# A change to a kernel

A Trainium2 kernel in raw Bass. Each change is traced through the code before it is run; then its result is given, and at the end why.

## The inputs

From the reference program:

~~~python
D_MODEL = 1024
BATCH = 1
SEQ = 512
DEPTH = 2
HEAD_DIM = 64
DIFF_HEADS = 4
DIFF_QK_W = DIFF_HEADS * 2 * HEAD_DIM
DIFF_V_W = DIFF_HEADS * 2 * HEAD_DIM
DIL_HEADS = 8
DIL_W = DIL_HEADS * HEAD_DIM
DIL_PATTERNS = ((128, 1), (512, 4), (2048, 16))
HGRN_HEADS = 4
HGRN_DK = 128
HGRN_DV = 128
HGRN_K_W = HGRN_HEADS * HGRN_DK
HGRN_V_W = HGRN_HEADS * HGRN_DV
HGRN_CHUNK = 64
N_BRANCH = 3
D_FF = 2816
Q_BLOCK = 128
NORM_EPS = 1e-6
N_ALIBI = DIFF_HEADS + DIL_HEADS
ALIBI_A_IDX = (0, 3, 6, 9)
ALIBI_B_IDX = (1, 2, 4, 5, 7, 8, 10, 11)
IN_SIZES = (DIFF_QK_W, DIFF_QK_W, DIFF_V_W, DIL_W, DIL_W, DIL_W,
            HGRN_K_W, HGRN_K_W, HGRN_K_W, HGRN_V_W, HGRN_V_W, N_BRANCH * D_MODEL)
D_IN = sum(IN_SIZES)
kernel_name = "hybrid_diffattn_dilated_hgrn2_gated_encoder"
_drawn_inputs = setup_inputs
def setup_inputs(seed: int = 0) -> dict:
    key = jax.random.key(seed)
    ks = jax.random.split(key, 24)
    f32 = jnp.float32
    dense = lambda k, shape, fan_in: jax.random.normal(k, shape, f32) * fan_in ** -0.5
    gain = lambda k, shape: 1.0 + 0.02 * jax.random.normal(k, shape, f32)
    return {
        "x": jax.random.normal(ks[0], (BATCH, SEQ, D_MODEL), f32),
        "ffn1_norm": gain(ks[1], (DEPTH, D_MODEL)),
        "ffn1_w_gate": dense(ks[2], (DEPTH, D_MODEL, D_FF), D_MODEL),
        "ffn1_w_up": dense(ks[3], (DEPTH, D_MODEL, D_FF), D_MODEL),
        "ffn1_w_down": dense(ks[4], (DEPTH, D_FF, D_MODEL), D_FF),
        "mix_norm": gain(ks[5], (DEPTH, D_MODEL)),
        "w_in": dense(ks[6], (DEPTH, D_MODEL, D_IN), D_MODEL),
        "diff_lambda_q1": 0.1 * jax.random.normal(ks[7], (DEPTH, HEAD_DIM), f32),
        "diff_lambda_k1": 0.1 * jax.random.normal(ks[8], (DEPTH, HEAD_DIM), f32),
        "diff_lambda_q2": 0.1 * jax.random.normal(ks[9], (DEPTH, HEAD_DIM), f32),
        "diff_lambda_k2": 0.1 * jax.random.normal(ks[10], (DEPTH, HEAD_DIM), f32),
        "diff_subln": gain(ks[11], (DEPTH, 2 * HEAD_DIM)),
        "hgrn_lower_bounds": 0.1 * jax.random.normal(ks[12], (DEPTH, HGRN_K_W), f32),
        "hgrn_norm": gain(ks[13], (DEPTH, HGRN_DV)),
        "w_branch_a": dense(ks[14], (DEPTH, DIFF_V_W, D_MODEL), DIFF_V_W),
        "w_branch_b": dense(ks[15], (DEPTH, DIL_W, D_MODEL), DIL_W),
        "w_branch_c": dense(ks[16], (DEPTH, HGRN_V_W, D_MODEL), HGRN_V_W),
        "w_out": dense(ks[17], (DEPTH, D_MODEL, D_MODEL), D_MODEL),
        "ffn2_norm": gain(ks[18], (DEPTH, D_MODEL)),
        "ffn2_w_gate": dense(ks[19], (DEPTH, D_MODEL, D_FF), D_MODEL),
        "ffn2_w_up": dense(ks[20], (DEPTH, D_MODEL, D_FF), D_MODEL),
        "ffn2_w_down": dense(ks[21], (DEPTH, D_FF, D_MODEL), D_FF),
        "final_norm": gain(ks[22], (D_MODEL,)),
    }
def setup_inputs(seed=0):
    import zlib
    import numpy as np
    out = dict(_drawn_inputs(seed))
    spreads = {}
    factors = {'ffn1_norm': 3.486,
     'diff_lambda_q2': 5.358,
     'diff_subln': 17.19,
     'hgrn_norm': 22.664,
     'ffn2_norm': 5.394,
     'final_norm': 7.98,
     'hgrn_lower_bounds': 3.149}
    for name, (base, spread) in spreads.items():
        noise = np.random.default_rng([zlib.crc32(name.encode()), seed]).standard_normal(out[name].shape)
        drawn = base * np.exp(spread * noise) if base else spread * noise
        out[name] = __import__('jax').numpy.asarray(drawn.astype(out[name].dtype))
    for name, factor in factors.items():
        out[name] = (out[name] * factor).astype(out[name].dtype)
    return out
~~~

## The kernel

This version passes the check below. Parts that the changes do not touch are left out, as marked.

~~~python
import concourse.bass as bass
from concourse import mybir
import numpy as np
F32 = mybir.dt.float32
F32R = mybir.dt.float32r
U8 = mybir.dt.uint8
BF16 = mybir.dt.bfloat16
ALU = mybir.AluOpType
ACT = mybir.ActivationFunctionType
AX = mybir.AxisListType
DEPTH, D, SEQ, DFF = 2, 1024, 512, 2816
P = 128
KD = D // P
KF = DFF // P
TT_ = SEQ // P
HALF = KF // 2
BRK = 512 // P
MB = KD + BRK
# ... lines 19 to 22 left out
LEVELS = (32, 16, 8, 4, 2, 1)
# ... lines 24 to 27 left out
GU = (0, 136)
DN = (44, 180)
C_P1 = 60
C_P2 = 68
C_P3 = 96
C_P4 = 112
C_P5 = 120
C_P6 = 128
CH = 196
G_FFN1, G_MIX, G_FFN2, G_SUB, G_HG, LB, OMLB, NLAM, NPAR = 0, 8, 16, 24, 25, 26, 30, 34, 36
def build(nc, xT, wgu, wdn, wproj, wmerge, wout, gains, final_g, lb_raw, lam_in, ident_c, masks_c,
# ... lines 39 to 41 left out
    with ctx:
        def at(name, words, offset, dt=F32):
            return nc.alloc_sbuf_tensor_at(name, [P, words], dt, offset=BASE + offset)
        def tiles(t, n=SEQ):
            return t[:, :].rearrange("p (a n) -> p a n", n=n)
        KB = 1024
        raw = tiles(at("raw", 4 * SLOT, 0), SLOT)
        w_hi = tiles(at("w_hi", 2 * SLOT, 24 * KB, F32R), SLOT)
        w_lo = tiles(at("w_lo", 2 * SLOT, 36 * KB, F32R), SLOT)
        x_hi = tiles(at("x_hi", KD * SEQ, 48 * KB, F32R))
        x_lo = tiles(at("x_lo", KD * SEQ, 64 * KB, F32R))
        HB = 80 * KB
        h = tiles(at("h", KD * SEQ, HB))
        ZB = 96 * KB
        zs = lambda s: ZB + 2 * KB * s
        z = tiles(at("z", 52 * SEQ, ZB))
        CB = zs(52)
        SB = CB + 6 * KB
        mask_f = tiles(at("mask_f", len(LEVELS) * P, zs(40)), P)
        act_hi = tiles(at("act_hi", KF * SEQ, zs(0), F32R))
# ... lines 62 to 68 stand in the diff
        ya_hi = tiles(at("ya_hi", 4 * SEQ, zs(0), F32R))
        ya_lo = tiles(at("ya_lo", 4 * SEQ, zs(5), F32R))
        yc_hi = tiles(at("yc_hi", 4 * SEQ, zs(10), F32R))
        yc_lo = tiles(at("yc_lo", 4 * SEQ, zs(15), F32R))
        yb_hi = tiles(at("yb_hi", 4 * SEQ, zs(24), F32R))
        yb_lo = tiles(at("yb_lo", 4 * SEQ, zs(28), F32R))
        merged = tiles(at("merged", KD * SEQ, zs(44)))
        m_hi = tiles(at("m_hi", KD * SEQ, zs(32), F32R))
        m_lo = tiles(at("m_lo", KD * SEQ, zs(0), F32R))
        o_f = at("o_f", SEQ, zs(20))
        o_sq = at("o_sq", SEQ, zs(21))
        gate_t = at("gate_t", SEQ, zs(22))
        gated = at("gated", SEQ, zs(23))
        S = at("S", 8 * SEQ, HB)[:, :].rearrange("p (m t n) -> p m t n", m=2, n=SEQ)
        pT_a = tiles(at("pT_a", 4 * SEQ, HB + 8 * KB))
        pT_b = [tiles(at(f"pT_b{m}", 4 * SEQ, zs(10 + 5 * m))) for m in range(2)]
        bias = tiles(at("bias", 2 * UW, SB), UW)
        q_hi = at("q_hi", SEQ, SB + 7 * KB, F32R)
        k_hi = at("k_hi", SEQ, SB + 9 * KB, F32R)
        q_lo = {"a": at("q_lo_a", SEQ, SB + 4 * UW, F32R), "b": at("q_lo_b", SEQ, zs(20), F32R)}
        k_lo = {"a": at("k_lo_a", SEQ, zs(23), F32R), "b": at("k_lo_b", SEQ, zs(21), F32R)}
        v_st = at("v_st", SEQ, SB + 11 * KB)
        v_tok = at("v_tok", SEQ, SB + 13 * KB)
        nf = tiles(at("nf", 2 * SEQ, HB))
        kk = tiles(at("kk", 2 * SEQ, HB + 4 * KB))
        ln1 = tiles(at("ln1", 2 * SEQ, HB + 8 * KB))
        gg = tiles(at("gg", 2 * SEQ, HB + 12 * KB))
        xy = [nf, ln1]
        run = tiles(at("run", 2 * SEQ, zs(36)))
        qk64 = tiles(at("qk64", 4 * SEQ, zs(38)))
        k_sum = at("k_sum", SEQ, zs(42))
        og_t = at("og_t", SEQ, zs(43))
        qkl = [tiles(at(f"qkl{b}", 2 * SEQ, zs(44 + 2 * b))) for b in range(2)]
        q_far = tiles(at("q_far", 6 * P, zs(48)), P)
        hq = at("hq", SEQ, zs(50))
        hi_st = at("hi_st", SEQ, zs(51))
        AT_ = at("AT", 5 * SEQ, SB)
        AT = tiles(AT_)
        ATd = tiles(AT_, SEQ + P)[:, :, 0:P]
# ... lines 108 to 111 left out
        ones = at("ones", P, CB + 512)
        masks = tiles(at("masks", len(LEVELS) * SEQ, CB + 1 * KB, U8))
        run_mask = at("run_mask", SEQ, CB + 4 * KB, BF16)
        par2 = at("par2", DEPTH * NPAR, CB + 5 * KB)
        small = at("small", 160, CB + 5 * KB + 320)
        par = small[:, 0:36]
        ms, rt, rs = small[:, 36:40], small[:, 40:44], small[:, 44:48]
        neg_max, p_sum, p_rs, p_c2 = small[:, 48:56], small[:, 56:64], small[:, 64:72], small[:, 72:76]
        lb_h = small[:, 76:78]
        warm = small[:, 78:79]
        tot, ttot = small[:, 80:96], small[:, 96:104]
        fin_g = small[:, 104:112]
# ... lines 124 to 130 stand in the diff
            hg_rt hg_rc hg_bc hg_out out_ready gate_ready m_ready""".split()
        sem = {n: ctx.enter_context(nc.semaphore(n)) for n in names}
        x_in = [ctx.enter_context(nc.semaphore(f"x_in{q}")) for q in range(4)]
        raw_in = [ctx.enter_context(nc.semaphore(f"raw_in{s}")) for s in range(4)]
        att = {b: {n: ctx.enter_context(nc.semaphore(f"{n}_{b}")) for n in
                   "tbl stage qk_split vt vtok sc ttr exp pd tr pt pv osq st ms rt rc bc out".split()} for b in "ab"}
        X = type("Sems", (), sem)
        def loaded(l, base, i, c):
            return ((l * (CH // 4) + i) + ((base + c) // 4 + 1)) * 16
        block = ctx.enter_context(nc.Block())
        @block.sync
        def _(sp):
            for q in range(4):
                sp.dma_start(h[:, 2 * q:2 * q + 2, :], xT.rearrange("(k p) n -> p k n", p=P)[:, 2 * q:2 * q + 2, :])\
                    .then_inc(x_in[q], 16)
            def chunk(l, base, i, c, src, row, words):
                n = l * CH + (base + c) + i * 4
# ... lines 148 to 150 left out
            def ffn(l, s):
                with sp.Fori(0, KF // 2) as i:
                    for c in range(4):
                        chunk(l, GU[s], i, c, wgu, l * 88 + i * 4 + (44 * s + c), D)
                with sp.Fori(0, KD // 2) as i:
                    for c in range(4):
                        chunk(l, DN[s], i, c, wdn, l * 32 + i * 4 + (16 * s + c), HALF * P)
            with sp.Fori(0, DEPTH) as l:
                ffn(l, 0)
                with sp.Fori(0, 9) as i:
                    for c in range(4):
                        chunk(l, C_P1, i, c, wproj, l * 44 + i * 4 + c, D)
                with sp.Fori(0, 4) as i:
                    chunk(l, C_P3, i, 0, wproj, l * 44 + i * 2 + 36, D)
                    chunk(l, C_P3, i, 1, wmerge, l * 24 + i * 2, SLOT)
                    chunk(l, C_P3, i, 2, wproj, l * 44 + i * 2 + 37, D)
                    chunk(l, C_P3, i, 3, wmerge, l * 24 + i * 2 + 1, SLOT)
                with sp.Fori(0, 4) as i:
                    for c in range(4):
                        chunk(l, C_P4, i, c, wmerge, l * 24 + i * 4 + (8 + c), SLOT)
                with sp.Fori(0, 2) as i:
                    for c in range(4):
                        chunk(l, C_P6, i, c, wout, l * 8 + i * 4 + c, D)
                ffn(l, 1)
            for k in range(KD):
                sp.wait_ge(X.out_ready, k + 1)
                sp.dma_start(out[k * P:(k + 1) * P, :], h_out[:, k, :]).then_inc(X.out_done, 16)
            sp.wait_ge(X.out_done, 16 * KD)
        @block.gpsimd
        def _(pool):
            pool.sem_inc(X.lo_done, 4)
            def split(l, base, i, c, words):
                n = l * CH + (base + c) + i * 4
                pool.wait_ge(raw_in[c], loaded(l, base, i, c))
                pool.wait_ge(X.chunk_done, n + 1)
                pool.nop(nofuse=True)
                w, hi, lo = raw[:, c, 0:words], w_hi[:, c % 2, 0:words], w_lo[:, c % 2, 0:words]
# ... lines 188 to 205 stand in the diff
                with pool.Fori(0, 4) as i:
                    for c in range(4):
                        split(l, C_P4, i, c, SLOT)
                with pool.Fori(0, 2) as i:
                    for c in range(4):
                        split(l, C_P6, i, c, D)
                ffn(l, 1)
        @block.tensor
        def _(pe):
            pe.sem_inc(X.chunk_done, 2)
            for b in "ab":
                pe.sem_inc(att[b]["sc"], 1)
            mm = nc.tensor.matmul
            def block_products(dst, c, blocks, xh, xl, start, stop):
                for b, k in blocks:
                    w1, w2 = w_hi[:, c % 2, b * P:(b + 1) * P], w_lo[:, c % 2, b * P:(b + 1) * P]
                    first, last = start and b == blocks[0][0], stop and b == blocks[-1][0]
                    mm(dst[:, :], w1, xh(k), start=first, stop=False)
                    mm(dst[:, :], w1, xl(k), start=False, stop=False)
                    m = mm(dst[:, :], w2, xh(k), start=False, stop=last)
                return m
            def weights(l, base, i, c, lag):
                n = l * CH + (base + c) + i * 4
                pe.wait_ge(X.lo_done, n + 5)
                if lag:
                    pe.wait_ge(X.prod_taken, n + 5 - lag)
            def phase_start(l, base):
                pe.wait_ge(X.prod_taken, l * CH + base + 4)
                pe.nop(nofuse=True)
            xh, xl = (lambda k: x_hi[:, k, :]), (lambda k: x_lo[:, k, :])
            def product(l, base, i, c, dst, lag=4):
                weights(l, base, i, c, lag)
                block_products(dst, c, [(k, k) for k in range(KD)], xh, xl, True, True)\
                    .then_inc(X.chunk_done, 1)
# ... lines 240 to 246 stand in the diff
                weights(l, base, i, c, 2)
                block_products(dst, c, [(k, k) for k in range(KD)], xh, xl, True, True)
            def branch_product(c, dst, yh, yl):
                block_products(dst, c, [(KD + k, k) for k in range(BRK)],
                               lambda k: yh[:, k, :], lambda k: yl[:, k, :], True, True)\
                    .then_inc(X.chunk_done, 1)
            def token_sums(sq, dst):
                for t in range(TT_):
                    m = mm(dst[:, t:t + 1], sq[:, t * P:(t + 1) * P], ones[:, 0:1], start=True, stop=True)
                return m
            def spread(dst):
                for t in range(TT_):
                    m = mm(dst[:, t * P:(t + 1) * P], rs[:, t:t + 1].broadcast_to([P, P]), ident[:, :],
                           start=True, stop=True)
                return m
            def norm(nu):
                pe.wait_ge(X.sq_added, nu * KD + KD)
                token_sums(sq_sum, bank[7]).then_inc(X.n_stat, 1)
                pe.wait_ge(X.n_rc, nu + 1)
                spread(bank[6]).then_inc(X.n_bc, 1)
            def ffn(l, s):
                phase_start(l, GU[s])
# ... lines 269 to 275 stand in the diff
                    for c in range(4):
                        weights(l, DN[s], i, c, 0 if c % 2 else 4)
                        pe.wait_ge(X.act_ready, l * 44 + (22 * s + (HALF, KF)[c % 2]))
                        block_products(bank[c - c % 2], c, [(k, (c % 2) * HALF + k) for k in range(HALF)],
# ... lines 280 to 285 left out
            def scores(b, u):
# ... lines 287 to 291 left out
                for g in range(8):
# ... lines 293 to 296 left out
                    q = slice(t * P, (t + 1) * P)
                    dst = bank[4 + g % 2][:, :]
                    mm(dst, q_hi[r, q], k_hi[r, :], start=True, stop=False)
                    mm(dst, q_hi[r, q], k_lo[b][r, :], start=False, stop=False)
# ... lines 301 to 313 stand in the diff
                def level(u, n, lhs, rhs):
                    pe.wait_ge(X.lev_taken, u * 8 + (n + 1))
                    b = bank[4 + n % 2]
                    for t in range(TT_):
                        m = mm(b[:, sl(t)], lhs[:, sl(t)], rhs[:, sl(t)], start=True, stop=True)
                    m.then_inc(X.lev_mm, 1)
                def head(i, last):
# ... lines 321 to 326 left out
                    for t in range(TT_):
                        a, b = slice(t * P, t * P + CS), slice(t * P + CS, (t + 1) * P)
                        mm(bank[5][0:CS, b], qk64[:, 2, a], qk64[:, 0, b], start=True, stop=True)
                        m = mm(bank[5][CS:P, a], qk64[:, 3, b], qk64[:, 1, a], start=True, stop=True)
# ... lines 331 to 336 left out
                    for a in range(4):
                        if a >= 2:
                            pe.wait_ge(X.od_taken, u * 4 + (a - 1))
                        for b in range(4):
                            if a != b:
                                rhs = q_far[:, far[a, b], :] if (a, b) in far else qk64[:, int(a > b), sl(b)]
                                m = mm(bank[6 + a % 2][:, sl(b)], qk64[:, 2 + int(a > b), sl(a)], rhs,
# ... lines 344 to 347 left out
                    for j in range(len(LEVELS)):
# ... lines 349 to 354 left out
                    for a in range(4):
                        m = mm(bank[6][:, :], i_tok[:, sl(a)], AT[:, a, :], start=(a == 0), stop=(a == 3))
# ... lines 357 to 362 left out
                        product(l, C_P2, i * 2, c, bank[c % 4])
                    pe.wait_ge(X.hg_rc, u + 1)
                    spread(bank[7]).then_inc(X.hg_bc, 1)
                with pe.Fori(0, 3) as i:
# ... lines 367 to 373 stand in the diff
                    scores("a", u)
                    gate_product(l, C_P3, i, 1, bank[2])
                    pe.wait_ge(X.hg_out, l * 4 + 4 + 1)
                    branch_product(1, bank[3], yc_hi, yc_lo)
                    pe.wait_ge(A["vtok"], u + 1)
                    for t in range(TT_):
# ... lines 380 to 383 left out
                    product(l, C_P3, i, 2, bank[1], lag=2)
                    pe.wait_ge(A["pt"], u * 4 + 4)
                    for k in range(TT_):
                        m = mm(bank[4][:, :], v_tok[:, k * P:(k + 1) * P], pT_a[:, k, :],
                               start=(k == 0), stop=(k == TT_ - 1))
                    m.then_inc(A["pv"], 1)
                    gate_product(l, C_P3, i, 3, bank[2])
                    pe.wait_ge(A["osq"], u + 1)
                    token_sums(o_sq, bank[5]).then_inc(A["st"], 1)
                    branch_product(3, bank[3], yc_hi, yc_lo)
# ... lines 394 to 400 stand in the diff
                        gate_product(l, C_P4, i, 2 * r, bank[0])
                        scores("b", u)
                        pe.wait_ge(A["out"], l * 4 + 4 + 1)
                        branch_product(2 * r, bank[1], ya_hi, ya_lo)
                        gate_product(l, C_P4, i, 2 * r + 1, bank[2])
# ... lines 406 to 413 left out
                        for m_ in range(2):
                            pe.wait_ge(B["pt"], u * 8 + 4 * (m_ + 1))
                            for k in range(TT_):
                                m = mm(bank[4][64 * m_:64 * m_ + 64, :],
# ... lines 418 to 433 stand in the diff
                                               lambda k: m_lo[:, k, :], k == 0, k == KD - 1)
                        m.then_inc(X.chunk_done, 1)
                norm(l * 3 + 2)
                ffn(l, 1)
            norm(DEPTH * 3)
        @block.scalar
        def _(act):
            A_ = nc.scalar.activation
            act.dma_start(par2[:, :].rearrange("p (l c) -> p l c", l=DEPTH)[:, :, 0:26], gains[:, :, :])\
                .then_inc(X.par_in, 16)
            act.dma_start(lbr, lb_raw[:, :]).then_inc(X.par_in, 16)
            act.dma_start(lamp[0:64, 0:8], lam_in[:, :]).then_inc(X.par_in, 16)
# ... lines 446 to 469 stand in the diff
                        n = l * CH + (GU[s] + 2 * v) + i * 4
                        act.wait_ge(X.chunk_done, n + 3)
                        act.wait_ge(X.prod_taken, n + 2)
                        A_(silu_g[:, v, :], bank[2 * v][:, :], ACT.Silu).then_inc(X.silu_done, 1)
            def take(l, base, i, c, slot):
                n = l * CH + (base + c) + i * 4
                act.wait_ge(X.chunk_done, n + 3)
                act.nop(nofuse=True)
                A_(z[:, bass.ds(slot, 1), :].rearrange("p a n -> p (a n)"), bank[c % 4][:, :], ACT.Copy)\
                    .then_inc(X.prod_taken, 1)
            def gate(l, base, i, c, b, count):
                n = l * CH + (base + c) + i * 4
                act.wait_ge(X.chunk_done, n + 3)
                act.wait_ge(X.gate_done, count + 1)
                A_(gate_t[:, :], bank[b][:, :], ACT.Tanh, scale=0.5).then_inc(X.gate_ready, 1)
            def stage(dst, slot):
                return A_(dst[:, :], z[:, bass.ds(slot, 1), :].rearrange("p a n -> p (a n)"), ACT.Copy)
            def attention_in(a, u, tables, qkv):
# ... lines 488 to 492 left out
                act.nop(nofuse=True)
# ... lines 494 to 497 left out
                A_(v_tok[:, :], bank[6][:, :], ACT.Copy).then_inc(a["vtok"], 1)
                for g in range(8):
                    act.wait_ge(a["ttr"], u * 8 + (g + 1) + 1)
                    A_(S[:, g // 4, g % 4, :], S[:, g // 4, g % 4, :], ACT.Exp, bias=neg_max[:, g:g + 1],
                       scale=-1.0, accum_out=p_sum[:, g:g + 1]).then_inc(a["exp"], 1)
            def p_columns(a, u, n, g, dst):
                t = g % 4
# ... lines 505 to 517 stand in the diff
                    A_(xy[j % 2][:, :, :], xy[j % 2][:, :, :], ACT.Exp).then_inc(X.lv_exp, 1)
                def head_start(i, u, taken):
                    act.wait_ge(X.prod_taken, taken)
                    act.wait_ge(X.lv_mul, u * 6 + 1)
                    act.nop(nofuse=True)
                    stage(hq, i + 10)
                    stage(hi_st, i + 15)
                    act.drain().then_inc(X.hg_stage, 1)
                    act.wait_ge(X.hg_nf, u + 1)
                    A_(kk[:, :, :], nf[:, :, :], ACT.Exp)
                    act.drain()
# ... lines 529 to 537 stand in the diff
                    act.drain().then_inc(X.hg_e, 1)
                    lv(u, 0)
                    lv(u, 1)
                def head(i, last):
                    u = l * 4 + i
                    act.wait_ge(X.hg_it, u + 1)
                    A_(i_tok[:, :], bank[6][:, :], ACT.Copy).then_inc(X.hg_itok, 1)
                    take(l, C_P2, i * 2, 0, i + 1)
                    for a in range(4):
# ... lines 547 to 549 left out
                        for lo_, hi_ in ((0, a), (a + 1, 4)):
                            if hi_ > lo_:
                                A_(AT[:, a, lo_ * P:hi_ * P], bank[6 + a % 2][:, lo_ * P:hi_ * P], ACT.Copy)
# ... lines 553 to 561 left out
                    act.nop(nofuse=True)
                    A_(og_t[:, :], z[:, bass.ds(i + 20, 1), :].rearrange("p a n -> p (a n)"), ACT.Tanh, scale=0.5)\
# ... lines 564 to 568 left out
                    A_(ho_sq[:, :], bank[6][:, :], ACT.Square)
                    A_(ho_f[:, :], bank[6][:, :], ACT.Copy)
                    act.drain().then_inc(X.hg_sq, 1)
                    if not last:
                        head_exps(u + 1)
                        take(l, C_P2, i * 2, 5, i + 25)
                    act.wait_ge(X.hg_ms, u + 1)
                    A_(rt, ms, ACT.Sqrt).then_inc(X.hg_rt, 1)
# ... lines 577 to 581 left out
                for c in range(4):
                    take(l, C_P1, 0, c, 5 * c)
                head_start(0, l * 4, l * CH + (C_P1 + 4 + 4))
                for c in range(4, 6):
                    take(l, C_P1, 0, c, 20 + 4 * (c - 4))
                head_exps(l * 4)
                for c in range(6, 8):
                    take(l, C_P1, 0, c, 20 + 4 * (c - 4))
                with act.Fori(0, 3) as i:
# ... lines 591 to 594 left out
                act.wait_ge(X.prod_taken, l * CH + (C_P3 + 4))
                act.nop(nofuse=True)
                with act.Fori(0, 4) as i:
                    u = l * 4 + i
                    attention_in(A, u, [i], (i + 24, i + 28, i + 32))
                    gate(l, C_P3, i, 1, 2, l * 24 + i * 2)
                    act.wait_ge(A["pd"], u * 4 + 4)
                    for t in range(TT_):
                        p_columns(A, u, 4, t, pT_a)
                    act.wait_ge(A["pv"], u + 1)
                    A_(o_sq[:, :], bank[4][:, :], ACT.Square)
                    A_(o_f[:, :], bank[4][:, :], ACT.Copy)
                    act.drain().then_inc(A["osq"], 1)
                    act.wait_ge(A["ms"], u + 1)
                    A_(rt, ms, ACT.Sqrt).then_inc(A["rt"], 1)
                    gate(l, C_P3, i, 3, 2, l * 24 + i * 2 + 1)
                B = att["b"]
                act.wait_ge(A["out"], l * 4 + 4 + 1)
                act.wait_ge(X.prod_taken, l * CH + (C_P4 + 4))
                act.nop(nofuse=True)
                with act.Fori(0, 2) as i:
                    for r in range(2):
# ... lines 617 to 620 left out
                        gate(l, C_P4, i, 2 * r, 0, l * 24 + i * 4 + (8 + 2 * r))
                        for g in range(8):
                            p_columns(B, u, 8, g, pT_b[g // 4])
                        gate(l, C_P4, i, 2 * r + 1, 2, l * 24 + i * 4 + (9 + 2 * r))
                act.wait_ge(B["out"], l * 4 + 4 + 1)
                act.wait_ge(X.h_saved, l * 16 + 16)
                act.dma_start(h[:, :, :], h_save.rearrange("(k p) n -> p k n", p=P)).then_inc(X.h_back, 16)
# ... lines 628 to 637 stand in the diff
            dve.sem_inc(X.prod_taken, 4)
            dve.sem_inc(X.lev_taken, 2)
            for s in (X.hg_out, X.lv_mul, X.gate_done, att["a"]["ttr"], att["a"]["out"], att["b"]["ttr"], att["b"]["out"]):
# ... lines 641 to 646 stand in the diff
            dve.drain().then_inc(X.pre_lam, 1)
            V.memset(run_mask[:, :].rearrange("p (c t) -> p c t", t=CS)[:, :, 0:1], 0.0)
            V.tensor_tensor(lbt[:, 8:12], lbr[:, 0:4], lbr[:, 4:8], ALU.max)
            dve.drain()
# ... lines 651 to 656 stand in the diff
            dve.drain()
            V.reciprocal(lbt[:, 8:12], lbt[:, 8:12])
            dve.drain()
            for l in range(DEPTH):
# ... lines 661 to 664 left out
                else:
                    V.tensor_tensor(par2[:, p0 + LB:p0 + LB + 4], lbt[:, 4:8], lbt[:, 8:12], ALU.mult)
                V.tensor_scalar(par2[:, p0 + NLAM:p0 + NLAM + 1], lamp[:, 16 + l:17 + l], -lam_init, None, ALU.add)
# ... lines 668 to 672 left out
            for l in range(DEPTH):
                p0 = l * NPAR
                V.tensor_scalar(par2[:, p0 + OMLB:p0 + OMLB + 4], par2[:, p0 + LB:p0 + LB + 4],
                                -1.0, 1.0, ALU.mult, ALU.add)
# ... lines 677 to 698 stand in the diff
                dve.wait_ge(rt_in, nu + 1)
                V.reciprocal(rs, rt).then_inc(done_rc, 1)
            def norm(nu, g0):
                inverse_rms(D, bank[7], X.n_ms, X.n_rt, X.n_rc, nu, X.n_stat)
# ... lines 703 to 713 stand in the diff
                with dve.Fori(0, KF // 2) as i:
                    for v in range(2):
                        n = l * CH + (GU[s] + 2 * v + 1) + i * 4
                        f = i * 2 + v
# ... lines 718 to 725 left out
                        V.tensor_tensor(lo, act_f[:, v, :], hi.bitcast(F32), ALU.subtract)
                        dve.drain().then_inc(X.act_ready, 1)
                V.memset(sq_sum[:, :], 0.0)
                dve.drain()
                with dve.Fori(0, KD // 2) as i:
                    for v in range(2):
# ... lines 732 to 734 left out
                        V.scalar_tensor_tensor(hj, bank[2 * v][:, :], 0.5, hj, ALU.mult, ALU.add)\
                            .then_inc(X.h_upd, 1)
                        dve.drain().then_inc(X.prod_taken, 2)
                        add_square(v, l * 24 + i * 2 + (8 + 16 * s + v))
            def take(l, base, i, c, b, slot):
                n = l * CH + (base + c) + i * 4
                dve.wait_ge(X.chunk_done, n + 3)
                dve.nop(nofuse=True)
                V.tensor_copy(z[:, bass.ds(slot, 1), :].rearrange("p a n -> p (a n)"), bank[b][:, :])\
                    .then_inc(X.prod_taken, 1)
            def gated_sum(l, base, i, c, b, count, j, how):
                dve.wait_ge(X.gate_ready, count + 1)
                dve.wait_ge(X.chunk_done, l * CH + (base + c + 3) + i * 4)
                mj = merged[:, bass.ds(j, 1), :].rearrange("p a n -> p (a n)")
                dst = mj if how == "first" else gated[:, :]
                V.scalar_tensor_tensor(dst, gate_t[:, :], 1.0, bank[b][:, :], ALU.add, ALU.mult)
                dve.drain().then_inc(X.prod_taken, 1)
                if how == "first":
                    dve.sem_inc(X.gate_done, 1)
                    return
                V.tensor_tensor(mj if how == "more" else gated[:, :], gated[:, :], mj, ALU.add)
                dve.drain().then_inc(X.gate_done, 1)
                if how == "last":
                    mh = m_hi[:, bass.ds(j, 1), :].rearrange("p a n -> p (a n)")
                    ml = m_lo[:, bass.ds(j, 1), :].rearrange("p a n -> p (a n)")
                    V.tensor_scalar(mh, gated[:, :], 0.5, None, ALU.mult)
                    dve.drain()
                    V.scalar_tensor_tensor(ml, gated[:, :], 0.5, mh.bitcast(F32), ALU.mult, ALU.subtract)
                    dve.drain().then_inc(X.m_ready, 1)
            def row_max(b, u, tables, slots):
                a = att[b]
                dve.wait_ge(a["stage"], u + 1)
                dve.nop(nofuse=True)
                V.tensor_tensor(q_lo[b][:, :], tile_of(z, slots[0]), q_hi[:, :].bitcast(F32), ALU.subtract)
                V.tensor_tensor(k_lo[b][:, :], tile_of(z, slots[1]), k_hi[:, :].bitcast(F32), ALU.subtract)
                dve.drain().then_inc(a["qk_split"], 1)
                dve.wait_ge(a["tbl"], (u + 1) * (16 * tables))
                for g in range(8):
                    m, t = divmod(g, 4)
                    dve.wait_ge(a["sc"], u * 8 + (g + 1) + 1)
                    dve.nop(nofuse=True)
                    V.tensor_tensor_reduce(out=S[:, m, t, :], in0=bank[4 + g % 2][:, :],
                                           in1=bias[:, m if tables == 2 else 0, 384 - t * P:384 - t * P + SEQ],
                                           scale=-SCALE, scalar=3.0e38, op0=ALU.add, op1=ALU.min,
# ... lines 779 to 783 left out
            def split(hi, lo, src):
                V.tensor_copy(hi, src)
                dve.drain()
                V.tensor_tensor(lo, src, hi.bitcast(F32), ALU.subtract)
            tile_of = lambda t, j: t[:, bass.ds(j, 1), :].rearrange("p a n -> p (a n)")
            with dve.Fori(0, DEPTH) as l:
                V.tensor_copy(par, par2[:, bass.ds(l * NPAR, NPAR)])
                dve.drain()
                norm(l * 3, G_FFN1)
                ffn(l, 0)
                norm(l * 3 + 1, G_MIX)
                dve.wait_ge(X.h_saved, l * 16 + 16)
                dve.nop(nofuse=True)
# ... lines 797 to 867 left out
                def head(i, last):
# ... lines 869 to 878 left out
                    for row, outer, d in ((0, 1, 0), (2, 0, 0), (1, 0, 1), (3, 1, 1)):
                        t_in = tot[:, 8 * d:8 * d + 8].rearrange("p (a s) -> p a s", s=2)[:, :, 1 - outer:2 - outer]
                        v = r4(qk64[:, row, :])[:, :, outer, :]
                        V.tensor_tensor(v, v, t_in.broadcast_to([P, TT_, CS]), ALU.mult)
# ... lines 883 to 892 left out
                    for j in range(len(LEVELS)):
                        level_mul(u, j)
                        if j + 2 < len(LEVELS):
# ... lines 896 to 898 left out
                    level_take(u, len(LEVELS) - 1)
# ... lines 900 to 902 left out
                    V.scalar_tensor_tensor(og_t[:, :], og_t[:, :], 1.0, tile_of(z, i + 20), ALU.add, ALU.mult)
# ... lines 904 to 907 left out
                    V.scalar_tensor_tensor(ho_f[:, :], ho_f[:, :], par[:, G_HG:G_HG + 1], bank[7][:, :],
# ... lines 909 to 912 left out
                    split(tile_of(yc_hi, i), tile_of(yc_lo, i), ho_f[:, :])
                    dve.drain().then_inc(X.hg_out, 1)
                head_gates(0, l * 4, l * CH + (C_P1 + 2 + 4))
                head_decays(l * 4)
                with dve.Fori(0, 3) as i:
# ... lines 918 to 920 left out
                with dve.Fori(0, 4) as i:
                    u = l * 4 + i
                    row_max("a", u, 1, (i + 24, i + 28))
                    V.tensor_scalar(p_c2, p_rs[:, 4:8], par[:, NLAM:NLAM + 1], None, ALU.mult)
                    for t in range(TT_):
                        V.tensor_scalar(S[:, 0, t, :], S[:, 0, t, :], p_rs[:, t:t + 1], None, ALU.mult)
                    dve.drain()
                    for t in range(TT_):
                        V.scalar_tensor_tensor(S[:, 0, t, :], S[:, 1, t, :], p_c2[:, t:t + 1], S[:, 0, t, :],
                                               ALU.mult, ALU.add).then_inc(A["pd"], 1)
                    take(l, C_P3, i, 0, 0, i + 36)
                    gated_sum(l, C_P3, i, 1, 3, l * 24 + i * 2, i * 2, "first")
                    take(l, C_P3, i, 2, 1, i + 40)
                    inverse_rms(P, bank[5], A["ms"], A["rt"], A["rc"], u, A["st"])
                    gated_sum(l, C_P3, i, 3, 3, l * 24 + i * 2 + 1, i * 2 + 1, "first")
                    dve.wait_ge(A["bc"], u + 1)
                    V.scalar_tensor_tensor(o_f[:, :], o_f[:, :], par[:, G_SUB:G_SUB + 1], bank[7][:, :],
                                           ALU.mult, ALU.mult)
                    dve.drain()
                    split(tile_of(ya_hi, i), tile_of(ya_lo, i), o_f[:, :])
                    dve.drain().then_inc(A["out"], 1)
                B = att["b"]
                with dve.Fori(0, 2) as i:
                    for r in range(2):
                        u = l * 4 + i * 2 + r
                        p = i * 2 + r
                        row_max("b", u, 2, (p * 5 + 4, p + 36))
                        for g in range(8):
# ... lines 949 to 958 stand in the diff
                V.memset(sq_sum[:, :], 0.0)
                dve.drain()
                dve.wait_ge(X.h_back, l * 16 + 16)
                dve.nop(nofuse=True)
                with dve.Fori(0, 2) as i:
                    for c in range(4):
                        dve.wait_ge(X.chunk_done, l * CH + (C_P6 + c + 3) + i * 4)
                        hj = tile_of(h, i * 4 + c)
                        V.tensor_tensor(hj, bank[c][:, :], hj, ALU.add).then_inc(X.h_upd, 1)
                        dve.drain().then_inc(X.prod_taken, 1)
                        add_square(c % 2, l * 24 + i * 4 + (16 + c))
                norm(l * 3 + 2, G_FFN2)
                ffn(l, 1)
            nu = DEPTH * 3
            inverse_rms(D, bank[7], X.n_ms, X.n_rt, X.n_rc, nu, X.n_stat)
            dve.wait_ge(X.n_bc, nu + 1)
            for k in range(KD):
# ... lines 976 to 991 left out
def level_masks():
    s, t = np.arange(P)[:, None], np.arange(P)[None, :]
    rows = [((s // (2 * m) == t // (2 * m)) & (s // m != t // m)) for m in LEVELS]
    return np.concatenate(rows, axis=1).astype(np.float32)
def kernel(**inputs):
# ... lines 997 to 1013 left out
    for l in range(DEPTH):
        for f in ("ffn1", "ffn2"):
            g = chunks(a[f + "_w_gate"][l], slice(None))
            u = chunks(a[f + "_w_up"][l], slice(None))
            gu.append(np.stack([g, u], axis=1).reshape(-1, P, D))
            d = blocks(a[f + "_w_down"][l], slice(None)).reshape(KD, P, 2, HALF * P).transpose(0, 2, 1, 3)
            dn.append(d.reshape(-1, P, HALF * P))
        proj.append(chunks(a["w_in"][l], order))
        gates = chunks(a["w_in"][l], slice(44, 68)).reshape(3, KD, P, D)
# ... lines 1023 to 1025 left out
    per_p = lambda v: v.reshape(DEPTH, -1, P).transpose(2, 0, 1)
# ... lines 1027 to 1029 left out
    arrays = {
        "xT": a["x"][0].T, "wgu": np.concatenate(gu), "wdn": np.concatenate(dn),
        "wproj": np.concatenate(proj), "wmerge": np.concatenate(mrg), "wout": np.concatenate(wo),
        "gains": gains, "final_g": a["final_norm"].reshape(KD, P).T,
        "lb_raw": per_p(a["hgrn_lower_bounds"]).reshape(P, -1), "lam_in": lam_in,
        "ident": np.eye(P, dtype=np.float32), "masks": level_masks(), "bias": alibi_tables(),
# ... lines 1036 to 1040 left out
    h_save = nc.dram_tensor("h_save", (D, SEQ), F32, kind="Internal").ap()
    out = nc.dram_tensor("out_T", (D, SEQ), F32, kind="ExternalOutput").ap()
# ... lines 1043 to 1045 left out
~~~

## The check

Each version is built for the chip and then run in the instruction-level simulator with its race detector on. The run must end, and the outputs must be finite and agree with the reference within bounds. A version can fail by a data race, a semaphore race, a deadlock, NaN or inf, wrong values, a read of memory that it has not written, or a refusal by the build. The simulator fills memory that was never written with NaN and refuses most reads of bytes that still belong to an earlier tile. The race detector takes semaphore waits and drains, with what follows from them, as order. Queue order serves between TensorE's matmuls and transposes, except in the row-tile case below; on another engine it does not order a compute instruction's write after an earlier compute instruction's read, whatever the distance. It also counts as data races, when nothing orders them, two engines on one PSUM bank and 32-partition quadrant, reads included; two matmuls from different row tiles of one tiling mode into one bank and quadrant; and two Pool instructions in which different Q7 cores both read or both write the same 16 partitions, the cores being counted from each operand's start partition. A wait on an engine's compute instruction covers its earlier compute instructions. Most reads of SBUF or PSUM bytes last written under another tensor's name are refused, padding included.

## Change 1, to the kernel above

~~~diff
--- before.py
+++ after.py
@@ -62,7 +62,7 @@
         act_lo = tiles(at("act_lo", KF * SEQ, zs(22), F32R))
         silu_g = tiles(at("silu_g", 2 * SEQ, zs(44)))
         act_f = tiles(at("act_f", 2 * SEQ, zs(46)))
-        x_f = tiles(at("x_f", 2 * SEQ, zs(48)))
+        x_f = tiles(at("x_f", 4 * SEQ, zs(48)))
         h_out = tiles(at("h_out", KD * SEQ, SB))
         h_sq = tiles(at("h_sq", 2 * SEQ, SB + 10 * KB))
         sq_sum = at("sq_sum", SEQ, SB + 14 * KB)
@@ -124,7 +124,7 @@
         lbr, lbt, lamp = small[:, 112:120], small[:, 120:132], small[:, 132:152]
         bank = [ctx.enter_context(nc.psum_tensor(f"bank{b}", [P, SEQ], F32)) for b in range(8)]
         names = """par_in sq_added const_in lo_done chunk_done prod_taken silu_done act_ready h_upd
-            sq_ready n_stat n_ms n_rt n_rc n_bc xf_ready xhi_ready xn_ready h_saved h_back out_done
+            sq_ready xn_odd n_stat n_ms n_rt n_rc n_bc xf_ready xhi_ready xn_ready h_saved h_back out_done
             pre_lam pre_exp par_ready gate_done
             hg_stage hg_it hg_itok hg_nf hg_ln hg_ar hg_kexp hg_rem hg_e hg_q64 hg_q128
             hg_og lv_sub lv_exp lv_mul lev_mm lev_taken od_mm od_taken hg_pv hg_sq hg_st hg_ms
@@ -188,18 +188,31 @@
                 nc.gpsimd.tensor_scalar(hi, w, 1.0, 0.0, ALU.mult, ALU.add)
                 pool.drain()
                 nc.gpsimd.tensor_tensor(lo, w, hi.bitcast(F32), ALU.subtract).then_inc(X.lo_done, 1)
+            def low_halves(nx):
+                for k in range(1, KD, 2):
+                    pool.wait_ge(X.xhi_ready, nx * KD + (k + 1))
+                    pool.nop(nofuse=True)
+                    nc.gpsimd.tensor_tensor(x_lo[:, k, :], x_f[:, k % 4, :], x_hi[:, k, :].bitcast(F32), ALU.subtract)\
+                        .then_inc(X.xn_odd, 1)
+            def first_splits(l, base, nx):
+                for c in range(4):
+                    if c == 2:
+                        low_halves(nx)
+                    split(l, base, 0, c, D)
             def ffn(l, s):
-                with pool.Fori(0, KF // 2) as i:
-                    for c in range(4):
-                        split(l, GU[s], i, c, D)
+                first_splits(l, GU[s], l * 3 + 2 * s)
+                with pool.Fori(0, KF // 2 - 1) as i:
+                    for c in range(4):
+                        split(l, GU[s] + 4, i, c, D)
                 with pool.Fori(0, KD // 2) as i:
                     for c in range(4):
                         split(l, DN[s], i, c, HALF * P)
             with pool.Fori(0, DEPTH) as l:
                 ffn(l, 0)
-                with pool.Fori(0, 9) as i:
-                    for c in range(4):
-                        split(l, C_P1, i, c, D)
+                first_splits(l, C_P1, l * 3 + 1)
+                with pool.Fori(0, 8) as i:
+                    for c in range(4):
+                        split(l, C_P1 + 4, i, c, D)
                 with pool.Fori(0, 4) as i:
                     for c in range(4):
                         split(l, C_P3, i, c, SLOT if c % 2 else D)
@@ -240,7 +253,10 @@
             def first_product(l, base, i, normed):
                 weights(l, base, i, 0, 4)
                 for k in range(KD):
-                    pe.wait_ge(X.xn_ready, normed + (k + 1))
+                    if k % 2:
+                        pe.wait_ge(X.xn_odd, normed + (k + 1) // 2)
+                    else:
+                        pe.wait_ge(X.xn_ready, normed + (k // 2 + 1))
                     m = block_products(bank[0], 0, [(k, k)], xh, xl, k == 0, k == KD - 1)
                 m.then_inc(X.chunk_done, 1)
             def gate_product(l, base, i, c, dst):
@@ -269,7 +285,7 @@
                 with pe.Fori(0, KF // 2) as i:
                     for c in range(4):
                         if c == 0:
-                            first_product(l, GU[s], i, l * 24 + 16 * s)
+                            first_product(l, GU[s], i, l * 12 + 8 * s)
                         else:
                             product(l, GU[s], i, c, bank[c])
                 with pe.Fori(0, KD // 2) as i:
@@ -301,13 +317,13 @@
                     mm(dst, q_lo[b][r, q], k_hi[r, :], start=False, stop=True).then_inc(a["sc"], 1)
             pe.wait_ge(X.const_in, 32)
             pe.wait_ge(X.pre_lam, 1)
-            mm(bank[7][:, 0:4], ones[0:64, :], lamp[0:64, 8:12], start=True, stop=True).then_inc(X.pre_exp, 1)
+            mm(bank[5][:, 0:4], ones[0:64, :], lamp[0:64, 8:12], start=True, stop=True).then_inc(X.pre_exp, 1)
             with pe.Fori(0, DEPTH) as l:
                 norm(l * 3)
                 ffn(l, 0)
                 norm(l * 3 + 1)
                 phase_start(l, C_P1)
-                first_product(l, C_P1, 0, l * 24 + 8)
+                first_product(l, C_P1, 0, l * 12 + 4)
                 for c in range(1, 8):
                     product(l, C_P1, 0, c, bank[c % 4])
                 sl = lambda t: slice(t * P, (t + 1) * P)
@@ -367,7 +383,6 @@
                     head(i, False)
                 head(3, True)
                 A = att["a"]
-                phase_start(l, C_P3)
                 with pe.Fori(0, 4) as i:
                     u = l * 4 + i
                     product(l, C_P3, i, 0, bank[0], lag=2)
@@ -394,7 +409,6 @@
                     pe.wait_ge(A["rc"], u + 1)
                     spread(bank[7]).then_inc(A["bc"], 1)
                 B = att["b"]
-                phase_start(l, C_P4)
                 with pe.Fori(0, 2) as i:
                     for r in range(2):
                         u = l * 4 + i * 2 + r
@@ -418,16 +432,14 @@
                                        v_tok[:, k * P + 64 * m_:k * P + 64 * m_ + 64], pT_b[m_][:, k, :],
                                        start=(k == 0), stop=(k == TT_ - 1))
                         m.then_inc(B["pv"], 1)
-                phase_start(l, C_P5)
                 with pe.Fori(0, 2) as i:
                     for c in range(4):
                         gate_product(l, C_P5, i, c, bank[2 * (c % 2)])
                         pe.wait_ge(B["out"], l * 4 + 4 + 1)
                         branch_product(c, bank[2 * (c % 2) + 1], yb_hi, yb_lo)
-                phase_start(l, C_P6)
                 with pe.Fori(0, 2) as i:
                     for c in range(4):
-                        weights(l, C_P6, i, c, 4)
+                        weights(l, C_P6, i, c, (2, 4, 3, 4)[c])
                         for k in range(KD):
                             pe.wait_ge(X.m_ready, l * KD + (k + 1))
                             m = block_products(bank[c], c, [(k, k)], lambda k: m_hi[:, k, :],
@@ -446,24 +458,20 @@
             act.dma_start(small[:, 104:112], final_g[:, :]).then_inc(X.par_in, 16)
             act.dma_start(ident[:, :], ident_c[:, :]).then_inc(X.const_in, 16)
             act.dma_start(mask_f[:, :, :], masks_c.rearrange("p (j n) -> p j n", n=P)).then_inc(X.const_in, 16)
-            act.wait_ge(X.pre_exp, 1)
-            act.wait_ge(X.pre_lam, 2)
-            A_(lamp[:, 12:16], bank[7][:, 0:4], ACT.Exp)
-            A_(lbt[:, 0:8], lbr, ACT.Exp)
-            act.drain().then_inc(X.pre_exp, 1)
-            def norm(nu):
+            def squares(nu):
                 for k in range(KD):
                     act.wait_ge(X.h_upd, nu * KD + (k + 1))
                     if k >= 2:
                         act.wait_ge(X.sq_added, nu * KD + (k - 1))
                     A_(h_sq[:, k % 2, :], h[:, k, :], ACT.Square).then_inc(X.sq_ready, 1)
+            def root(nu):
                 A_(warm, ones[:, 0:1], ACT.Sqrt)
                 act.wait_ge(X.n_ms, nu + 1)
                 A_(rt, ms, ACT.Sqrt).then_inc(X.n_rt, 1)
             def halves(nx):
                 for k in range(KD):
                     act.wait_ge(X.xf_ready, nx * KD + (k + 1))
-                    A_(x_hi[:, k, :], x_f[:, k % 2, :], ACT.Copy).then_inc(X.xhi_ready, 1)
+                    A_(x_hi[:, k, :], x_f[:, k % 4, :], ACT.Copy).then_inc(X.xhi_ready, 1)
             def ffn(l, s):
                 with act.Fori(0, KF // 2) as i:
                     for v in range(2):
@@ -505,13 +513,21 @@
                 act.wait_ge(a["tr"], u * n + (g + 1))
                 A_(dst[:, :, t * P:(t + 1) * P], bank[6 + g % 2][:, :].rearrange("p (k n) -> p k n", n=P),
                    ACT.Copy).then_inc(a["pt"], 1)
+            squares(0)
+            act.wait_ge(X.pre_exp, 1)
+            act.wait_ge(X.pre_lam, 2)
+            A_(lamp[:, 12:16], bank[5][:, 0:4], ACT.Exp)
+            A_(lbt[:, 0:8], lbr, ACT.Exp)
+            act.drain().then_inc(X.pre_exp, 1)
             with act.Fori(0, DEPTH) as l:
-                norm(l * 3)
+                root(l * 3)
                 halves(l * 3)
                 ffn(l, 0)
-                norm(l * 3 + 1)
+                squares(l * 3 + 1)
+                root(l * 3 + 1)
                 halves(l * 3 + 1)
-                act.wait_ge(X.xn_ready, l * 24 + 16)
+                act.wait_ge(X.xn_ready, l * 12 + 8)
+                act.wait_ge(X.xf_ready, l * 24 + 16)
                 act.dma_start(h_save.rearrange("(k p) n -> p k n", p=P), h[:, :, :]).then_inc(X.h_saved, 16)
                 def lv(u, j):
                     act.wait_ge(X.lv_sub, u * 6 + (j + 1))
@@ -529,9 +545,9 @@
                     A_(ln1[:, :, :], kk[:, :, :], ACT.Ln, bias=1.0)
                     A_(gg[:, :, :], kk[:, :, :], ACT.Ln, bias=1.0, scale=lb_h[:, 0:1])
                     act.drain().then_inc(X.hg_ln, 1)
+                def head_exps(u):
                     act.wait_ge(X.hg_ar, u + 1)
                     A_(kk[:, :, :], nf[:, :, :], ACT.Exp).then_inc(X.hg_kexp, 1)
-                def head_exps(u):
                     act.wait_ge(X.hg_rem, u + 1)
                     A_(qk64[:, 0:2, :], run[:, :, :], ACT.Exp)
                     A_(qk64[:, 2:4, :], qk64[:, 2:4, :], ACT.Exp)
@@ -628,10 +644,12 @@
                 with act.Fori(0, 2) as i:
                     for c in range(4):
                         gate(l, C_P5, i, c, 2 * (c % 2), l * 24 + i * 4 + (16 + c))
-                norm(l * 3 + 2)
+                squares(l * 3 + 2)
+                root(l * 3 + 2)
                 halves(l * 3 + 2)
                 ffn(l, 1)
-            norm(DEPTH * 3)
+                squares(l * 3 + 3)
+            root(DEPTH * 3)
         @block.vector
         def _(dve):
             V = nc.vector
@@ -641,6 +659,17 @@
                 dve.sem_inc(s, 1)
             V.memset(ones[:, :], 1.0)
             V.memset(run_mask[:, :], 1.0)
+            V.memset(sq_sum[:, :], 0.0)
+            dve.drain()
+            def add_square(v, tile):
+                dve.wait_ge(X.sq_ready, tile + 1)
+                V.tensor_tensor(sq_sum[:, :], h_sq[:, v, :], sq_sum[:, :], ALU.add)
+                dve.drain().then_inc(X.sq_added, 1)
+            for k in range(KD):
+                if k % 2 == 0:
+                    dve.wait_ge(x_in[k // 2], 16)
+                    dve.sem_inc(X.h_upd, 2)
+                add_square(k % 2, k)
             dve.wait_ge(X.par_in, 64)
             V.tensor_tensor(lamp[0:64, 8:10], lamp[0:64, 0:2], lamp[0:64, 2:4], ALU.mult)
             V.tensor_tensor(lamp[0:64, 10:12], lamp[0:64, 4:6], lamp[0:64, 6:8], ALU.mult)
@@ -651,6 +680,10 @@
             V.tensor_tensor(lbr[:, 0:4], lbr[:, 0:4], lbt[:, 8:12], ALU.subtract)
             V.tensor_tensor(lbr[:, 4:8], lbr[:, 4:8], lbt[:, 8:12], ALU.subtract)
             dve.drain().then_inc(X.pre_lam, 1)
+            dve.wait_ge(X.const_in, 32)
+            V.tensor_copy(masks[:, :, :].rearrange("p j (a n) -> p j a n", n=P),
+                          mask_f[:, :, :].rearrange("p j (a n) -> p j a n", a=1)
+                          .broadcast_to([P, len(LEVELS), TT_, P]))
             dve.wait_ge(X.pre_exp, 2)
             V.tensor_tensor(lbt[:, 8:12], lbt[:, 0:4], lbt[:, 4:8], ALU.add)
             V.tensor_tensor(lamp[:, 16:18], lamp[:, 14:16], lamp[:, 12:14], ALU.subtract)
@@ -677,22 +710,6 @@
             V.memset(par2[:, NLAM + 1:NLAM + 2], 0.0)
             V.memset(par2[:, NPAR + NLAM + 1:NPAR + NLAM + 2], 0.0)
             dve.drain()
-            V.memset(sq_sum[:, :], 0.0)
-            dve.drain()
-            def add_square(v, tile):
-                dve.wait_ge(X.sq_ready, tile + 1)
-                V.tensor_tensor(sq_sum[:, :], h_sq[:, v, :], sq_sum[:, :], ALU.add)
-                dve.drain().then_inc(X.sq_added, 1)
-            for k in range(KD):
-                if k % 2 == 0:
-                    dve.wait_ge(x_in[k // 2], 16)
-                    dve.sem_inc(X.h_upd, 2)
-                add_square(k % 2, k)
-                if k % 2 == 1 and k < KD - 1:
-                    dve.wait_ge(X.const_in, 32)
-                    V.tensor_copy(masks[:, k - 1:k + 1, :].rearrange("p j (a n) -> p j a n", n=P),
-                                  mask_f[:, k - 1:k + 1, :].rearrange("p j (a n) -> p j a n", a=1)
-                                  .broadcast_to([P, 2, TT_, P]))
             def inverse_rms(width, stat, done_ms, rt_in, done_rc, nu, ready):
                 dve.wait_ge(ready, nu + 1)
                 V.tensor_scalar(ms, stat[:, 0:4], 1.0 / width, EPS, ALU.mult, ALU.add).then_inc(done_ms, 1)
@@ -703,11 +720,13 @@
                 dve.wait_ge(X.n_bc, nu + 1)
                 for k in range(KD + 1):
                     if k < KD:
-                        V.scalar_tensor_tensor(x_f[:, k % 2, :], h[:, k, :], par[:, g0 + k:g0 + k + 1],
+                        if k in (5, 7):
+                            dve.wait_ge(X.xn_odd, nu * 4 + (k - 3) // 2)
+                        V.scalar_tensor_tensor(x_f[:, k % 4, :], h[:, k, :], par[:, g0 + k:g0 + k + 1],
                                                bank[6][:, :], ALU.mult, ALU.mult).then_inc(X.xf_ready, 1)
-                    if k >= 1:
+                    if k % 2:
                         dve.wait_ge(X.xhi_ready, nu * KD + k)
-                        V.tensor_tensor(x_lo[:, k - 1, :], x_f[:, (k - 1) % 2, :],
+                        V.tensor_tensor(x_lo[:, k - 1, :], x_f[:, (k - 1) % 4, :],
                                         x_hi[:, k - 1, :].bitcast(F32), ALU.subtract)
                         dve.drain().then_inc(X.xn_ready, 1)
             def ffn(l, s):
@@ -949,10 +968,10 @@
                             V.tensor_scalar(S[:, g // 4, g % 4, :], S[:, g // 4, g % 4, :], p_rs[:, g:g + 1],
                                             None, ALU.mult).then_inc(B["pd"], 1)
                         gated_sum(l, C_P4, i, 2 * r, 1, l * 24 + i * 4 + (8 + 2 * r), i * 4 + 2 * r, "more")
+                        gated_sum(l, C_P4, i, 2 * r + 1, 3, l * 24 + i * 4 + (9 + 2 * r), i * 4 + 2 * r + 1, "more")
                         dve.wait_ge(B["pv"], u + 1)
                         split(tile_of(yb_hi, i * 2 + r), tile_of(yb_lo, i * 2 + r), bank[4][:, :])
                         dve.drain().then_inc(B["out"], 1)
-                        gated_sum(l, C_P4, i, 2 * r + 1, 3, l * 24 + i * 4 + (9 + 2 * r), i * 4 + 2 * r + 1, "more")
                 with dve.Fori(0, 2) as i:
                     for c in range(4):
                         gated_sum(l, C_P5, i, c, 2 * (c % 2) + 1, l * 24 + i * 4 + (16 + c), i * 4 + c, "last")
~~~

### Trace

1. The hunks, in order.
   - `x_f` goes from 2 to 4 tiles at zs(48); new semaphore `xn_odd`.
   - Pool gains `low_halves` (odd `x_lo` tiles) and `first_splits`; the first loops of GU and C_P1 are peeled by one trip.
   - `first_product` waits on `xn_odd` or `xn_ready`, with `normed` halved.
   - The lambda matmul moves from bank 7 to bank 5.
   - `phase_start` is removed for C_P3, C_P4, C_P5 and C_P6; the C_P6 lags become (2,4,3,4).
   - ACT: `norm` splits into `squares` and `root`, `squares(0)` comes before the prelude exps, the h_save waits change, and the `hg_ar` exp moves into `head_exps`.
   - DVE: first squares earlier, one mask copy instead of three, even `x_lo` tiles only, and the second P4 `gated_sum` goes before the `pv` split.

2. Space. `x_f` covers 4 × 2 KB from zs(48), ending at zs(52) = CB. The added half lies over `hq`, `hi_st` and merged tiles 6 and 7. Merged is last read in the "last" `gated_sum`, which drains before `norm(l*3+2)` on the same engine. `hi_st` is written by ACT over slot 3 only after products are taken, and the first product waited for all `xn_odd`, so Pool's read of slot 3 is over. The new tiles stay in bounds.

3. Does a slot of `x_f` get overwritten while being read? Within a norm:
   - k=4 writes slot 0. ACT's read of tile 0 is covered by `xhi_ready` ≥ 1 at k=1 and ≥ 3 at k=3; DVE's own read was drained at k=1.
   - k=5 writes slot 1. ACT's tile 1 is covered by ≥ 3; Pool's tile 1 by `xn_odd` ≥ nu*4+1.
   - k=6 writes slot 2. ACT's tile 2 is covered by ≥ 3, and DVE's own read was drained at k=3.
   - k=7 writes slot 3. ACT's tile 3 is covered by ≥ 5 at k=5; Pool's tile 3 by `xn_odd` ≥ nu*4+2.
   
   Across norms, tiles 5 and 7 on Pool are covered through `xn_odd`, PE and `chunk_done`. Each reuse has its wait.

4. Values for PE. Each norm gives 4 increments of each semaphore. Layer 1, ffn2: nx=5, so 20 = 1*12+8. C_P1: nx=l*3+1 gives l*12+4. For k=7, `(7+1)//2` = 4 Pool increments; for k=6, `6//2+1` = 4 DVE increments, made at k=7 after `x_lo[6]` drained. Pool waits `xhi_ready` ≥ nx*8+k+1, so both `x_f[k]` and `x_hi[k]` are written. Its operands are SBUF only, with the dtype and form already used in `split`. The counts match.

5. Can Pool block itself? `split` c=0 and c=1 wait for `chunk_done` ≥ n+1, which needs chunks n-2 of the previous phase, no part of the new norm. `low_halves` then waits for ACT's `halves`, which needs only `xf_ready`. DVE at k=5 needs one Pool increment, which needs `xhi_ready` 2; at k=7 it needs two, hence `xhi_ready` 4. ACT supplies both from tiles DVE has already produced. c=2 needs product 0, which can run once the low halves are in. There is no cycle.

6. Peeled loops. Trips: 1+10 = 11 for GU, and 1+8 = 9 for C_P1. With base+4, n begins at base+4, and `loaded` takes (base+4+c)//4+1. Chunk numbering is unchanged.

7. Prelude. DVE drains `ones` and `sq_sum` before `h_upd`. ACT's `squares(0)` needs only `h_upd` and `sq_added`; then DVE goes on to `pre_lam` 1, PE to `pre_exp` 1, DVE to `pre_lam` 2, and ACT to `pre_exp` 2. DVE's mask copy needs only the two constant DMAs. PE may now write bank 7 with `token_sums` while ACT still reads the lambda sums, but those are in bank 5. Later bank 5 work is far behind DVE's `pre_exp` wait and `n_rc`. The mask copy covers all 6 levels, and the drains after it precede `act_lo` over `mask_f`.

8. Squares and root. `squares(l*3+3)` closes a layer and `root(l*3)` opens the next; after layer 1 come `squares(6)` and `root(6)`. `h_sq` slots are reused after `n_ms`, which follows all of `sq_added`. The h_save waits are xn 4*(l*3+2) = l*12+8 and xf l*24+16. Both are reachable.

9. P2 to P3 without `phase_start`. n=96, lag 2: `prod_taken` ≥ 99 leaves at most chunk 95 untaken, and that is bank 3. Bank 0 held chunk 92. n=97 needs 100, so bank 2 and bank 3 are free. Could DVE's take of chunk 96 stand in for ACT's of 95? DVE does `row_max("a")` first, whose `stage` comes after ACT's own wait for `C_P3 + 4`. It cannot. Some P2 takers are in omitted lines; the printed ones are ACT's. Banks 4 to 7 are entered through ACT's stage.

10. P3 to P4. n=112 waits for chunks up to 110: bank 0 (108) and bank 1 (110) are free. n=113 waits for 111: bank 2 and bank 3, whose ACT gate read precedes DVE's `prod_taken` through `gate_ready`. P4 to P5: n=120 waits for 118, the last user of banks 0 and 1; n=121 waits for 119, the last of banks 2 and 3. All increments from P3 on are DVE's, in order.

11. P5 to P6. Chunk 126 used banks 0 and 1, 127 used banks 2 and 3. n=128, lag 2, needs ≤126: bank 0 free. n=129 writes bank 1; its own wait reaches only 125, but PE has already waited for 126. n=130, lag 3, needs ≤127: bank 2. n=131, lag 4, needs ≤127: bank 3. The second trip, n=132, asks for 130, which DVE takes without needing PE further. The uneven lags fit the banks.

12. DVE's swap in P4. `gated_sum` 2r+1 now waits for ACT's gate, which follows eight `p_columns`; these need `tr` and `pd`, and DVE has issued all `pd`. ACT does not need `B["out"]` of the same u on a printed line. `yb` readers still wait for all of `B["out"]`. Bank 4's reuse by the next `scores` rests on omitted lines; the old `prod_taken` waits did not order it either, since n=114 needs only 112.

13. The moved exp. ACT still does kexp before `hg_rem`. In the first head, takes of chunks 4 and 5 now precede it; they need PE products freed by ACT's own takes. In later heads the `hg_pv` part lies between, and DVE's matching waits are omitted. No printed line makes that part depend on `hg_kexp` of the next head.

14. Weighing. No fault was found in the printed lines. The riskiest new access is Pool's read of `x_f` slot 3 against DVE's k=7 write, closed by `dve.wait_ge(X.xn_odd, nu * 4 + (k - 3) // 2)`. The residual risk is a hang in the omitted head lines. The forecast is a pass.

Verdict before the run: it passes the check (chance of passing: 85 in 100).

### Result

The version passed the check.

## Why change 1 passed

A near version failed with a data race:

~~~text
PsumBankConflict: PSUM bank conflict (core 0): Activation READ(bank7) and the earlier PE WRITE(bank7) both use PSUM bank 7, partitions 0-31, and nothing orders them: the earlier instruction is PE instruction #5 and engine Activation is only synchronized with PE instructions through #1.
Prior Instruction I-1422 :  PE Matmult out=[dt.float32@bank7_set+3:[[512, 128], [1, 1]]] in=[dt.float32@ones_109_set:[[128, 128], [1, 1]], dt.float32@sq_sum_64_set+384:[[512, 128], [1, 128]]] start_tensor_calc=True stop_tensor_calc=True tile_size=(128, 128) tile_position=(0, 0)  update:S[n_stat]++1
[cut]
~~~

From that version to this one:

~~~diff
--- before.py
+++ after.py
@@ -318,5 +318,5 @@
             pe.wait_ge(X.const_in, 32)
             pe.wait_ge(X.pre_lam, 1)
-            mm(bank[7][:, 0:4], ones[0:64, :], lamp[0:64, 8:12], start=True, stop=True).then_inc(X.pre_exp, 1)
+            mm(bank[5][:, 0:4], ones[0:64, :], lamp[0:64, 8:12], start=True, stop=True).then_inc(X.pre_exp, 1)
             with pe.Fori(0, DEPTH) as l:
                 norm(l * 3)
@@ -517,5 +517,5 @@
             act.wait_ge(X.pre_exp, 1)
             act.wait_ge(X.pre_lam, 2)
-            A_(lamp[:, 12:16], bank[7][:, 0:4], ACT.Exp)
+            A_(lamp[:, 12:16], bank[5][:, 0:4], ACT.Exp)
             A_(lbt[:, 0:8], lbr, ACT.Exp)
             act.drain().then_inc(X.pre_exp, 1)
~~~

The change puts `squares(0)` ahead of `act.wait_ge(X.pre_exp, 1)` on ACT, and moves DVE's first eight `add_square` calls ahead of the lambda work. `sq_added` can then reach 8 before ACT reads the lambda sums. PE's first norm waits only for `X.sq_added` before `token_sums(sq_sum, bank[7])`, so nothing holds it behind the `Exp` read.

What keeps this right is the bank: `mm(bank[5][:, 0:4], ...)` and `A_(lamp[:, 12:16], bank[5][:, 0:4], ACT.Exp)`. The near version differs only in using `bank[7]` in those two lines. Its message names an Activation read of bank 7 against PE #5, the matmul that updates `n_stat`, with Activation synchronized only through PE #1. By the order of the code, #1 is likely the lambda matmul and #2 to #5 the four token sums.

Before the change ACT did the lambda `Exp` before any square, so `sq_ready` and `sq_added` placed the token sums after that read.

The deciding rule is that two engines on one PSUM bank and quadrant need an order. The message states it, and the Trainium skill's PSUM page gives the same rule, reads included.

On a chip. No chip run of this version is shown, and a pass in the simulator leaves that open.

The trace in hindsight. The forecast was right. Step 7 decided it: it says PE "may now write bank 7 with `token_sums` while ACT still reads the lambda sums", and closes that by bank 5. Step 14 ranked `x_f` slot 3 as riskiest instead; its closing wait recounts correctly, to `nu * 4 + 2` at k=7. The limits in steps 9 to 11 recount as stated: n=96 leaves 95, n=129 reaches 125, n=130 reaches 127. Steps 9, 12 and 13 rested partly on left-out lines: P2 takers, reuse of bank 4, and DVE's side of the moved exp. The pass settles those for the checker only.

To carry over. When work on one engine is moved ahead of a PSUM read, check whether that work had been ordering the next writer of the same bank behind the read. If so, and the two share a 32-partition quadrant, put the read in another bank or add a wait that orders the writer behind it.
